# A change to a kernel

A Trainium2 kernel in Tile for eight cores. Each change is traced through the code before it is run; then its result is given, and at the end why.

## The inputs

From the reference program:

~~~python
D_MODEL = 1024
BATCH = 1
SEQ = 256
DEPTH = 1
MEM_LEN = 256
D_RNN = D_MODEL
LRU_HEADS = 16
LRU_HEAD_DIM = D_RNN // LRU_HEADS
LRU_CONV = 4
LRU_C = 8.0
D_CONV = D_MODEL
CONF_KERNEL = 31
N_BRANCH = 2
D_IN = 2 * D_RNN + 2 * D_CONV + N_BRANCH * D_MODEL
XA_HEADS = 4
XA_HEAD_DIM = D_MODEL // XA_HEADS
N_EXPERTS = 32
TOP_K = 4
D_EXPERT = D_MODEL
SWIGLU_ALPHA = 1.702
SWIGLU_LIMIT = 7.0
MOE_BLOCK = 256
NORM_EPS = 1e-5
kernel_name = "hybrid_rglru_conformer_xattn_moe_encoder"
~~~

The reference program's inputs, by name, type and shape, before any split over the cores:

~~~text
x: bfloat16 [1, 256, 1024]
mem: bfloat16 [1, 256, 1024]
norm_mix_g: bfloat16 [1, 1024]
w_in: bfloat16 [1, 1024, 6144]
b_branch_gate: bfloat16 [1, 2, 1024]
lru_conv_w: bfloat16 [1, 4, 1024]
lru_conv_b: bfloat16 [1, 1024]
lru_w_a: bfloat16 [1, 2, 16, 64, 64]
lru_b_a: bfloat16 [1, 2, 1024]
lru_w_i: bfloat16 [1, 2, 16, 64, 64]
lru_b_i: bfloat16 [1, 2, 1024]
lru_lambda: bfloat16 [1, 2, 1024]
w_rnn_out: bfloat16 [1, 1024, 1024]
conf_dw_w: bfloat16 [1, 31, 1024]
conf_dw_b: bfloat16 [1, 1024]
conf_ln_g: bfloat16 [1, 1024]
conf_ln_b: bfloat16 [1, 1024]
w_conf_out: bfloat16 [1, 1024, 1024]
w_out: bfloat16 [1, 1024, 1024]
norm_xa_g: bfloat16 [1, 1024]
norm_mem_g: bfloat16 [1, 1024]
xa_w_q: bfloat16 [1, 1024, 1024]
xa_w_kv: bfloat16 [1, 1024, 2048]
xa_w_o: bfloat16 [1, 1024, 1024]
norm_ffn_g: bfloat16 [1, 1024]
router_w: bfloat16 [1, 1024, 32]
router_b: bfloat16 [1, 32]
exp_w_up: bfloat16 [1, 32, 1024, 2048]
exp_b_up: bfloat16 [1, 32, 2048]
exp_w_down: bfloat16 [1, 32, 1024, 1024]
exp_b_down: bfloat16 [1, 32, 1024]
final_norm_g: bfloat16 [1024]
~~~

## The kernel

This version passes the check below.

~~~python
import concourse.bass as bass
from concourse import mybir
BF = mybir.dt.bfloat16
F32 = mybir.dt.float32
I32 = mybir.dt.int32
AF = mybir.ActivationFunctionType
ALU = mybir.AluOpType
AX = mybir.AxisListType
ALL = ("core_a", "core_b", "hbm")
RG = [list(range(8))]
EPS = 1e-5
DEBUG = ""
NRING = 6
SLOT = 4096
NTMP = 10
CAP = 64
def input_shard_spec():
    col = (None, None, ALL)
    return {
        "b_branch_gate": col,
        "lru_conv_w": col,
        "lru_conv_b": (None, ALL),
        "lru_w_a": (None, None, ALL, None, None),
        "lru_b_a": col,
        "lru_w_i": (None, None, ALL, None, None),
        "lru_b_i": col,
        "lru_lambda": col,
        "w_rnn_out": col,
        "conf_dw_w": col,
        "conf_dw_b": (None, ALL),
        "conf_ln_g": (None, ALL),
        "conf_ln_b": (None, ALL),
        "w_conf_out": col,
        "w_out": col,
        "norm_xa_g": (None, ALL),
        "xa_w_q": (None, None, ("core_a", "core_b")),
        "xa_w_o": col,
        "norm_ffn_g": (None, ALL),
        "router_w": (None, ALL, None),
        "exp_w_up": (None, ALL, None, None),
        "exp_b_up": (None, ALL, None),
        "exp_w_down": (None, ALL, None, None),
        "exp_b_down": (None, ALL, None),
        "final_norm_g": (ALL,),
    }
def kernel(tc, ins, outs):
    nc = tc.nc
    V, S, G, T = nc.vector, nc.scalar, nc.gpsimd, nc.tensor
    out = outs[0]
    def dep(a, b):
        tc.add_manual_dep(
            a.ins, b.ins.name,
            mybir.DependencyInfo(mybir.DependencyClass.Sync, mybir.DependencyReason.DATA),
            reason="bounded load queue")
    with tc.sbuf_pool(name="cst", bufs=1) as cp, tc.sbuf_pool(name="tmp", bufs=NTMP) as tp, tc.sbuf_pool(name="big", bufs=1) as bp:
        names = [0]
        def sb(shape, dt=F32, pool=cp):
            names[0] += 1
            return pool.tile(shape, dt, name=f"t{names[0]}")
        def tmp(shape, dt=F32):
            return tp.tile(shape, dt, name="tmp")
        def at(off, shape, dt=BF):
            names[0] += 1
            return bp.tile(shape, dt, name=f"b{names[0]}", offset=int(off))
        BX = 0
        M1 = [24832 + i * SLOT for i in range(9)]
        M2 = [24832 + (9 + i) * SLOT for i in range(7)]
        M3 = [24832 + (16 + i) * SLOT for i in range(4)]
        RS = [24832 + (20 + i) * SLOT for i in range(NRING)]
        st_sb, stg = sb([128, 4]), sb([128, 8, 4])
        yr, yrg = sb([128, 512], BF), at(M3[0], [128, 8, 512])
        sl, slg = [sb([128, 256], BF) for _ in range(2)], [at(M3[2 + a], [128, 8, 256]) for a in range(2)]
        x2p, x2g = [sb([128, 97]) for _ in range(2)], [sb([128, 8, 97]) for _ in range(2)]
        rec = [sb([128, 8, 128], BF) for _ in range(2)]
        x3p, x3g = [sb([128, 65]) for _ in range(2)], [sb([128, 8, 65]) for _ in range(2)]
        mgo, x1p, oo = ([sb([128, w], d) for _ in range(2)] for w, d in ((256, BF), (129, F32), (256, BF)))
        ident = sb([128, 128], BF)
        G.memset(ident[:], 0.0)
        G.affine_select(out=ident[:], in_=ident[:], compare_op=ALU.not_equal, fill=1.0, base=0,
                        pattern=[[-1, 128]], channel_multiplier=1)
        mhalf = sb([128, 4])
        V.memset(mhalf[:], -0.5)
        pid = nc.sync.partition_id()
        xt = at(M1[3], [128, 2, 1024])
        nc.sync.dma_start(out=xt[:], in_=ins["x"][0].rearrange("(a p) f -> p a f", p=128))
        R0, R1, R2 = sb([8, 128], BF), sb([50, 128], BF), sb([7, 128], BF)
        row = {}
        n = 0
        for nm, ap, cnt, eng in (
            ("gmix", ins["norm_mix_g"][0].rearrange("(k p) -> k p", p=128), 8, R0),
            ("dw", ins["conf_dw_w"][0], 31, R1),
            ("cw", ins["lru_conv_w"][0], 4, R1), ("cb", ins["lru_conv_b"][:, :], 1, R1),
            ("lam", ins["lru_lambda"][0], 2, R1), ("ba", ins["lru_b_a"][0], 2, R1), ("bi", ins["lru_b_i"][0], 2, R1),
            ("gmem", ins["norm_mem_g"][0].rearrange("(k p) -> k p", p=128), 8, R1),
            ("db", ins["conf_dw_b"][:, :], 1, 0), ("lg", ins["conf_ln_g"][:, :], 1, 0),
            ("lb", ins["conf_ln_b"][:, :], 1, 0), ("bg", ins["b_branch_gate"][0], 2, 0),
            ("gxa", ins["norm_xa_g"][:, :], 1, 0), ("gff", ins["norm_ffn_g"][:, :], 1, 0),
        ):
            n = {"dw": 8, "db": 60}.get(nm, n)
            row[nm] = (n, cnt, ap)
            if eng:
                n0 = n - (0 if eng is R0 else 8)
                S.dma_start(out=eng[n0:n0 + cnt, :], in_=ap)
            if nm == "cb":
                S.activation(sb([128, 1])[:], mhalf[:, 0:1], AF.Tanh)
            n += cnt
        def small(*nms):
            for nm in nms:
                n, c, ap = row[nm]
                nc.sync.dma_start(out=R2[n - 60:n - 60 + c, :], in_=ap)
        wbd = at(M1[6] + 8960, [128, 4, 128])
        G.memset(wbd[:], 0.0)
        def gatew(gi, nm):
            for h in range(2):
                nc.sync.dma_start(
                    out=wbd[h * 64:(h + 1) * 64, gi:gi + 2, h * 64:(h + 1) * 64],
                    in_=ins[nm][0, :, h].rearrange("z i j -> i z j"))
        wi = at(M1[0], [128, 6, 8, 128])
        wv_in = ins["w_in"][0].rearrange("(k p) (s f) -> p s k f", p=128, s=6)
        def load_wi(s):
            nc.sync.dma_start(out=wi[:, s], in_=wv_in[:, s, :, bass.ds(pid * 128, 128)])
        load_wi(3)
        load_wi(2)
        gatew(0, "lru_w_a")
        load_wi(0)
        gatew(2, "lru_w_i")
        memt = at(M2[0], [128, 2, 1024])
        nc.sync.dma_start(out=memt[:], in_=ins["mem"][0].rearrange("(a p) f -> p a f", p=128))
        load_wi(1)
        small("db", "lg")
        load_wi(4)
        small("lb", "bg")
        load_wi(5)
        small("gxa", "gff")
        pidv = nc.vector.partition_id()
        def colw(nm, off):
            t = at(off, [128, 8, 128])
            nc.sync.dma_start(out=t[:], in_=ins[nm][0].rearrange("(k p) f -> p k f", p=128))
            return t
        rw, rbr, fgr, bup, bdn = sb([128, 32], BF), sb([1, 32], BF), sb([1, 128], BF), sb([64, 128], BF), sb([4, 1024], BF)
        wrnn = colw("w_rnn_out", M2[3])
        nc.sync.dma_start(out=rw[:], in_=ins["router_w"][0])
        kvv = ins["xa_w_kv"][0].rearrange("(k p) f -> p k f", p=128)
        wk, wv, wq = at(M2[5], [128, 8, 256]), sb([128, 8, 128], BF), at(M2[6], [128, 8, 256])
        nc.sync.dma_start(out=wk[:], in_=kvv[:, :, bass.ds((pid // 2) * 256, 256)])
        nc.sync.dma_start(out=rbr[:], in_=ins["router_b"][:, :])
        nc.sync.dma_start(out=wv[:], in_=kvv[:, :, bass.ds(pid * 128 + 1024, 128)])
        nc.sync.dma_start(out=fgr[:], in_=ins["final_norm_g"][:].rearrange("(o f) -> o f", o=1))
        wcf = colw("w_conf_out", M2[3] + 2048)
        nc.sync.dma_start(out=bup[:], in_=ins["exp_b_up"][0].rearrange("e (f p) -> (e f) p", p=128))
        wout = colw("w_out", M2[4])
        nc.sync.dma_start(out=bdn[:], in_=ins["exp_b_down"][0])
        nc.sync.dma_start(out=wq[:], in_=ins["xa_w_q"][0].rearrange("(k p) f -> p k f", p=128))
        wo = colw("xa_w_o", M2[4] + 2048)
        after = [None]
        order = RS + [M1[6], M1[7], M1[8]] + M1[0:6] + [M2[0]] + M3 + [M2[3], M2[1], M2[2], M2[5], M2[6], M2[4]]
        cnt = [0]
        def wtile():
            cnt[0] += 1
            return at(order[(cnt[0] - 1) % len(order)], [128, 2, 1024])
        def stream(t, src):
            for h in range(2):
                d = nc.sync.dma_start(out=t[:, h], in_=src[h])
                if after[0] is not None:
                    dep(d, after[0])
        sched = [("u", 0), ("u", 1), ("d", 0), ("u", 2), ("d", 1), ("u", 3), ("d", 2), ("d", 3)]
        bank = {"u": [[] for _ in range(4)], "d": [[] for _ in range(4)]}
        srcs = []
        for kind, e in sched:
            for k in range(8 if kind == "u" else 4):
                if kind == "u":
                    src = ins["exp_w_up"][0, e, k * 128:(k + 1) * 128, :]
                    srcs.append((kind, e, [src[:, 0:1024], src[:, 1024:2048]]))
                else:
                    src = ins["exp_w_down"][0, e, k * 256:(k + 1) * 256, :]
                    srcs.append((kind, e, [src[0:128, :], src[128:256, :]]))
        done, freed = [0], [0]
        def stream_to(n_):
            while done[0] < min(n_, len(srcs)):
                t = wtile()
                kind, e, src = srcs[done[0]]
                stream(t, src)
                bank[kind][e].append(t)
                done[0] += 1
        def burst(n_, ins_=None):
            after[0] = ins_
            stream_to(done[0] + n_)
            after[0] = None
        def used():
            freed[0] += 1
            stream_to(freed[0] + len(order))
        stream_to(NRING)
        identf = sb([128, 128])
        V.tensor_copy(identf[:], ident[:])
        tri = sb([128, 128], BF)
        G.memset(tri[:], 1.0)
        G.affine_select(out=tri[:], in_=tri[:], compare_op=ALU.is_ge, fill=0.0, base=0,
                        pattern=[[1, 128]], channel_multiplier=-1)
        io_i = sb([128, CAP], I32)
        G.iota(io_i[:], pattern=[[1, CAP]], base=1, channel_multiplier=0)
        onesb = sb([128, 128], BF)
        V.memset(onesb[:], 1.0)
        onesf = sb([128, 128])
        V.memset(onesf[:], 1.0)
        iot = sb([128, CAP], BF)
        V.tensor_copy(iot[:], io_i[:])
        vpad = sb([128, 2, 286], BF)
        V.memset(vpad[:], 0.0)
        xpad = sb([128, 2, 259], BF)
        V.memset(xpad[:], 0.0)
        cc_cm = tc.collective(replica_groups=RG, shared_outs=[t[:] for t in (stg, yrg, *slg)], sems=4)
        cc = cc_cm.__enter__()
        sem = list(cc.sems)
        H = [slice(a * 128, (a + 1) * 128) for a in range(2)]
        def split(dst, src):
            S.copy(dst[:, 0], src)
            return V.tensor_tensor(dst[:, 1], src, dst[:, 0], op=ALU.subtract)
        def gather(dst, src):
            s = sem.pop()
            nd = len(dst.shape)
            inc = cc.remote_dma_broadcast_einops(dst[:], src[:], remote_sem=s, repeat="R p f -> S p R f")
            cc.wait_inc(s, inc, acquire=[dst[:]])
        def pow_m05(dst, src, n_):
            G.tensor_tensor(dst, src, mhalf[:, 0:n_], op=ALU.pow)
        def rstd_of(ss, n_=2):
            t = sb([128, n_])
            r = sb([128, n_])
            V.tensor_scalar(t[:], ss, 1.0 / 1024, EPS, op0=ALU.mult, op1=ALU.add)
            pow_m05(r[:], t[:], n_)
            return r
        fin_dbg = []
        psU_cm = tc.psum_pool(name="psU", bufs=1)
        pu2 = psU_cm.__enter__()
        psA_cm = tc.psum_pool(name="psA", bufs=6)
        pp = psA_cm.__enter__()
        def ps(shape, dt=F32):
            return pp.tile(shape, dt, name="ps")
        def mm(o, l, r, i, n_):
            T.matmul(o, l, r, start=(i == 0), stop=(i == n_ - 1))
        wrm = sb([128, 512], BF)
        V.memset(wrm[:], 0.0)
        pw = ps([128, 512])
        vec = sb([128, 96])
        def rows(R, n, lo):
            p = ps([128, n], BF)
            T.transpose(p[:], R[:], ident[0:n, 0:n])
            V.tensor_copy(vec[:, lo:lo + n], p[:])
        def vc(nm, i=0, w=1):
            return vec[:, row[nm][0] + i:row[nm][0] + i + w]
        hvec = sb([128, 96])
        def hv(nm, i=0, w=1):
            return hvec[:, row[nm][0] + i:row[nm][0] + i + w]
        vecb, hident, dg = sb([128, 64], BF), sb([128, 128], BF), at(M1[6], [128, 35, 128])
        sp, ch, nch = sb([128, 2]), sb([128, 2]), sb([128, 2])
        bro, rwf = sb([128, 160]), sb([128, 32])
        rb, fg = bro[:, 0:32], bro[:, 32:160]
        def prep_vectors():
            V.tensor_scalar(hident[:], ident[:], 0.5, None, op0=ALU.mult)
            V.tensor_copy(vecb[:, 0:58], vec[:, 0:58])
            V.tensor_scalar(hvec[:, 0:58], vec[:, 0:58], 0.5, None, op0=ALU.mult)
            d0 = row["dw"][0] + 16
            G.tensor_tensor(dg[:, 16:31], hident[:].unsqueeze(1).to_broadcast([128, 15, 128]),
                            vecb[:, d0:d0 + 15].unsqueeze(2).to_broadcast([128, 15, 128]), op=ALU.mult)
        def taps(js):
            for j in js:
                V.tensor_scalar(dg[:, j], hident[:], vc("dw", j), None, op0=ALU.mult)
        def taps4():
            V.tensor_tensor(dg[:, 31:35], identf[:].unsqueeze(1).to_broadcast([128, 4, 128]),
                            vc("cw", 0, 4).unsqueeze(2).to_broadcast([128, 4, 128]), op=ALU.mult)
        def prep_lambda():
            u0, u1, u2, u3 = sb([128, 2]), sb([128, 2]), sb([128, 2]), sb([128, 2])
            V.tensor_scalar(u0[:], vc("lam", 0, 2), -1.0, None, op0=ALU.mult)
            V.tensor_tensor(u0[:], u0[:], vc("lam", 0, 2), op=ALU.max)
            S.activation(u1[:], u0[:], AF.Exp, scale=-1.0)
            yield
            V.tensor_scalar(u2[:], u1[:], 1.0, None, op0=ALU.add)
            S.activation(u3[:], u2[:], AF.Ln)
            yield
            V.tensor_scalar(u0[:], u2[:], -1.0, None, op0=ALU.add)
            V.tensor_tensor(u0[:], u1[:], u0[:], op=ALU.subtract)
            V.reciprocal(u2[:], u2[:])
            V.tensor_tensor(u0[:], u0[:], u2[:], op=ALU.mult)
            V.tensor_tensor(u3[:], u3[:], u0[:], op=ALU.add)
            V.tensor_scalar(u0[:], vc("lam", 0, 2), -1.0, 0.0, op0=ALU.mult, op1=ALU.max)
            V.tensor_tensor(sp[:], u0[:], u3[:], op=ALU.add)
            V.tensor_scalar(ch[:], sp[:], -4.0, None, op0=ALU.mult)
            V.tensor_scalar(nch[:], sp[:], 4.0, None, op0=ALU.mult)
            yield
        def prep_rows():
            pb = ps([128, 160])
            T.matmul(pb[:, 0:32], onesb[0:1, :], rbr[:], start=True, stop=True)
            T.matmul(pb[:, 32:160], onesb[0:1, :], fgr[:], start=True, stop=True)
            V.tensor_copy(bro[:], pb[:])
            V.tensor_copy(rwf[:], rw[:])
        def norm_stats(src):
            ss = sb([128, 2])
            junk, jv = tmp([128, 1024], BF), tmp([128, 1024], BF)
            V.tensor_tensor_reduce(out=jv[:], in0=src[:, 1], in1=src[:, 1], scale=1.0, scalar=0.0, op0=ALU.mult, op1=ALU.add, accum_out=ss[:, 1:2])
            S.activation(junk[:], src[:, 0], AF.Square, accum_out=ss[:, 0:1])
            return ss
        def norm_T(src, bs):
            pq = {b: ps([128, 2, 256], BF) for b in bs}
            for b in bs:
                for i in range(2):
                    for a in range(2):
                        k = 2 * b + i
                        T.transpose(pq[b][:, i, a * 128:(a + 1) * 128], src[:, a, k * 128:(k + 1) * 128], ident[:])
            return pq
        def norm_split(pq, gname, o):
            for b in pq:
                for i in range(2):
                    S.activation(o[:, 2 * b + i, 0], pq[b][:, i], AF.Copy, scale=vc(gname, 2 * b + i))
                for i in range(2):
                    kk = 2 * b + i
                    V.scalar_tensor_tensor(o[:, kk, 1], pq[b][:, i], vc(gname, kk), o[:, kk, 0], op0=ALU.mult, op1=ALU.subtract)
        def bcast_rows(cols):
            w = cols.shape[1]
            p = ps([128, w * 128])
            for j in range(w):
                T.matmul(p[:, j * 128:(j + 1) * 128], cols[:, j:j + 1].to_broadcast([128, 128]), identf[:], start=True, stop=True)
            return p
        ET = mybir.EngineType
        order_cm = tc.manual_schedule(engines={ET.PE, ET.DVE, ET.Activation})
        order_cm.__enter__()
        ssx = norm_stats(xt)
        hT = at(M1[4], [128, 8, 2, 256])
        def warm(n):
            p = ps([128, 512])
            for _ in range(n):
                T.matmul(p[:], wrm[:, 0:128], wrm[:], start=True, stop=True)
        warm(4)
        ph = norm_T(xt, range(4))
        rows(R0, 8, 0)
        warm(4)
        rows(R1, 50, 8)
        rx = rstd_of(ssx[:])
        prep_vectors()
        norm_split(ph, "gmix", hT)
        lam_steps = prep_lambda()
        next(lam_steps)
        rbc = sb([128, 256])
        def zacc(p, s, lo=0, hi=16):
            for i in range(lo, hi):
                mm(p[:], wi[:, s, i // 2], hT[:, i // 2, i % 2], i, 16)
        def zout(p):
            o = tmp([128, 256])
            V.tensor_tensor(o[:], p[:], rbc[:], op=ALU.mult)
            return o
        pzg = ps([128, 256])
        zacc(pzg, 3)
        prb = bcast_rows(rx)
        next(lam_steps)
        S.copy(rbc[:], prb[:])
        taps(range(0, 6))
        zg = zout(pzg)
        pzv = ps([128, 256])
        zacc(pzv, 2)
        thg = tmp([128, 256])
        S.activation(thg[:], zg[:], AF.Tanh, scale=0.5)
        taps(range(6, 14))
        zv = zout(pzv)
        vf = tmp([128, 256])
        V.scalar_tensor_tensor(vf[:], thg[:], 1.0, zv[:], op0=ALU.add, op1=ALU.mult)
        pzr = ps([128, 256])
        zacc(pzr, 0)
        split(vpad[:, :, 15:271], vf[:])
        taps(range(14, 16))
        taps4()
        next(lam_steps)
        zr = zout(pzr)
        split(xpad[:, :, 2:258], zr[:])
        pc, pxc = ps([128, 256]), ps([128, 256])
        xc, xcs = sb([128, 256]), sb([128, 2, 256], BF)
        def conv(lo, hi):
            for j in range(lo, hi):
                mm(pc[:], dg[:, j // 2], vpad[:, j % 2, j // 2:j // 2 + 256], j, 62)
        mT = at(M2[1], [128, 8, 2, 256])
        norm_split(norm_T(memt, (0, 1)), "gmem", mT)
        conv(0, 16)
        for i in range(8):
            mm(pxc[:], dg[:, 31 + i // 2], xpad[:, i % 2, i // 2:i // 2 + 256], i, 8)
        V.tensor_scalar(xc[:], pxc[:], vc("cb"), None, op0=ALU.add)
        split(xcs, xc[:])
        norm_split(norm_T(memt, (2, 3)), "gmem", mT)
        conv(16, 26)
        pr, pi = ps([128, 2, 256]), ps([128, 2, 256])
        for pz, w0 in ((pr, 0), (pi, 2)):
            for z in range(2):
                for q in range(2):
                    mm(pz[:, z], wbd[:, w0 + z], xcs[:, q], q, 2)
        conv(26, 62)
        ssm = sb([128, 2])
        mjunk = tmp([128, 1024], BF)
        for a in range(2):
            V.tensor_tensor_reduce(out=mjunk[:], in0=memt[:, a], in1=memt[:, a], scale=1.0, scalar=0.0, op0=ALU.mult, op1=ALU.add, accum_out=ssm[:, a:a + 1])
        mr = rstd_of(ssm[:])
        thr, thi = tmp([128, 2, 256]), tmp([128, 2, 256])
        av, qv = tmp([128, 2, 256]), tmp([128, 2, 256])
        for z in range(2):
            S.activation(thr[:, z], pr[:, z], AF.Tanh, scale=0.5, bias=hv("ba", z))
        for z in range(2):
            S.activation(av[:, z], thr[:, z], AF.Exp, scale=ch[:, z:z + 1], bias=ch[:, z:z + 1])
        for z in range(2):
            S.activation(qv[:, z], thr[:, z], AF.Tanh, scale=nch[:, z:z + 1], bias=nch[:, z:z + 1])
        for z in range(2):
            S.activation(thi[:, z], pi[:, z], AF.Tanh, scale=0.5, bias=hv("bi", z))
        a2, uu = tmp([128, 2, 256]), tmp([128, 2, 256])
        G.tensor_tensor(a2[:], av[:], av[:], op=ALU.mult)
        for z in range(2):
            V.scalar_tensor_tensor(uu[:, z], thi[:, z], 1.0, xc[:], op0=ALU.add, op1=ALU.mult)
        V.scalar_tensor_tensor(a2[:], a2[:], 1.0, qv[:], op0=ALU.add, op1=ALU.mult)
        S.activation(a2[:], a2[:], AF.Sqrt)
        V.scalar_tensor_tensor(uu[:], uu[:], 0.5, a2[:], op0=ALU.mult, op1=ALU.mult)
        hf, hb = tmp([128, 256]), tmp([128, 258])
        V.tensor_tensor_scan(hf[:], av[:, 0], uu[:, 0], 0.0, op0=ALU.mult, op1=ALU.add)
        rows(R2, 7, 60)
        c2 = sb([128, 2, 256])
        V.tensor_scalar(c2[:, 0], pc[:], vc("db"), None, op0=ALU.add)
        S.activation(c2[:, 1], c2[:, 0], AF.Square)
        V.tensor_tensor_scan(hb[:, 256:0:-1], av[:, 1, ::-1], uu[:, 1, ::-1], 0.0, op0=ALU.mult, op1=ALU.add)
        G.tensor_tensor(hf[:], hf[:], hb[:, 1:257], op=ALU.add)
        V.tensor_scalar(hvec[:, 60:67], vec[:, 60:67], 0.5, None, op0=ALU.mult)
        pzgr = ps([128, 256])
        zacc(pzgr, 1, 0, 8)
        pst = ps([128, 4])
        for a in range(2):
            for q in range(2):
                T.matmul(pst[:, 2 * q + a:2 * q + a + 1], c2[:, q, a * 128:(a + 1) * 128], onesf[:, 0:1], start=True, stop=True)
        zacc(pzgr, 1, 8, 16)
        sent = V.tensor_copy(st_sb[:], pst[:])
        gather(stg, st_sb)
        burst(3, sent)
        zgr = zout(pzgr)
        sg, tg, ge = tmp([128, 256]), tmp([128, 256]), tmp([128, 256])
        S.activation(sg[:], zgr[:], AF.Square)
        V.tensor_scalar(sg[:], sg[:], 0.044715, 1.0, op0=ALU.mult, op1=ALU.add)
        V.tensor_tensor(sg[:], sg[:], zgr[:], op=ALU.mult)
        S.activation(tg[:], sg[:], AF.Tanh, scale=0.7978845608028654)
        tg0, tg1 = sb([128, 256]), sb([128, 256])
        pz0, pz1 = ps([128, 256]), ps([128, 256])
        zacc(pz0, 4)
        zacc(pz1, 5)
        xo = sb([128, 2, 128], BF)
        V.tensor_copy(xo[:], xt[:, :, bass.ds(pidv * 128, 128)])
        pxo = ps([128, 256], BF)
        for a in range(2):
            T.transpose(pxo[:, H[a]], xo[:, a], ident[:])
        xT = sb([128, 256])
        S.copy(xT[:], pxo[:])
        tot = sb([128, 4])
        mv, ab, mq = sb([128, 4]), sb([128, 4]), sb([128, 2])
        V.scalar_tensor_tensor(ge[:], tg[:], 1.0, zgr[:], op0=ALU.add, op1=ALU.mult)
        V.tensor_reduce(tot[:], stg[:].rearrange("p r s -> p s r"), axis=AX.X, op=ALU.add)
        V.tensor_scalar(mv[:], tot[:], 1.0 / 1024, None, op0=ALU.mult)
        V.tensor_tensor(mq[:], mv[:, 0:2], mv[:, 0:2], op=ALU.mult)
        V.tensor_tensor(mq[:], mv[:, 2:4], mq[:], op=ALU.subtract)
        V.tensor_scalar(mq[:], mq[:], 0.0, EPS, op0=ALU.max, op1=ALU.add)
        pow_m05(ab[:, 0:2], mq[:], 2)
        V.scalar_tensor_tensor(hf[:], ge[:], 0.5, hf[:], op0=ALU.mult, op1=ALU.mult)
        V.scalar_tensor_tensor(ab[:, 2:4], mv[:, 0:2], -1.0, ab[:, 0:2], op0=ALU.mult, op1=ALU.mult)
        sent = split(yr[:].rearrange("p (h t) -> p h t", h=2), hf[:])
        gather(yrg, yr)
        pab = bcast_rows(ab)
        z0 = zout(pz0)
        S.activation(tg0[:], z0[:], AF.Tanh, scale=0.5, bias=hv("bg", 0))
        cn, thn = tmp([128, 256]), tmp([128, 256])
        V.tensor_tensor(cn[:], c2[:, 0], pab[:, 0:256], op=ALU.mult)
        V.tensor_tensor(cn[:], cn[:], pab[:, 256:512], op=ALU.add)
        S.activation(thn[:], cn[:], AF.Tanh, scale=hv("lg"), bias=hv("lb"))
        V.tensor_scalar(cn[:], cn[:], hv("lg"), hv("lb"), op0=ALU.mult, op1=ALU.add)
        for a in range(2):
            V.scalar_tensor_tensor(cn[:, H[a]], thn[:, H[a]], 1.0, cn[:, H[a]], op0=ALU.add, op1=ALU.mult)
            sent = split(sl[a][:].rearrange("p (h t) -> p h t", h=2), cn[:, H[a]])
            gather(slg[a], sl[a])
        burst(2, sent)
        z1 = zout(pz1)
        S.activation(tg1[:], z1[:], AF.Tanh, scale=0.5, bias=hv("bg", 1))
        KT, Vm, mbs = sb([128, 2, 256]), sb([128, 2, 128]), sb([128, 256])
        def keys(dt):
            p = ps([128, 256])
            for k in range(16):
                mm(p[:], wk[:, k // 2, dt * 128:(dt + 1) * 128], mT[:, k // 2, k % 2], k, 16)
            V.tensor_tensor(KT[:, dt], p[:], mbs[:], op=ALU.mult)
        def values():
            for mt in range(2):
                p = ps([128, 128])
                for k in range(16):
                    mm(p[:], mT[:, k // 2, k % 2, mt * 128:(mt + 1) * 128], wv[:, k // 2], k, 16)
                S.mul(Vm[:, mt], p[:], mr[:, mt:mt + 1])
        mbc = bcast_rows(mr)
        S.copy(mbs[:], mbc[:])
        keys(0)
        prep_rows()
        def mm2(o, w, x, a=None):
            for k in range(16):
                c = (k % 2) * 256 if a is None else (k % 2) * 128
                mm(o[:], w[:, k // 2], x[:, k // 2, c:c + (256 if a is None else 128)], k, 16)
        pya = ps([128, 256])
        mm2(pya, wrnn, yrg)
        V.scalar_tensor_tensor(tg0[:], tg0[:], 1.0, pya[:], op0=ALU.add, op1=ALU.mult)
        cc_cm.__exit__(None, None, None)
        mg, og = ([at(M + a * SLOT, [128, 8, 256]) for a in range(2)] for M in (BX, BX + 8192))
        x1g = [at(BX + 16384 + a * 4128, [128, 8, 129], F32) for a in range(2)]
        cc_cm = tc.collective(replica_groups=RG, shared_outs=[t[:] for t in (*mg, *x1g, *og, *x2g, *rec, *x3g)], sems=12)
        cc = cc_cm.__enter__()
        sem = list(cc.sems)
        def merge(a):
            p = ps([128, 128])
            mm2(p, wcf, slg[a], a)
            V.scalar_tensor_tensor(tg1[:, H[a]], tg1[:, H[a]], 1.0, p[:], op0=ALU.add, op1=ALU.mult)
            V.tensor_tensor(tg0[:, H[a]], tg0[:, H[a]], tg1[:, H[a]], op=ALU.add)
            sent = split(mgo[a][:].rearrange("p (h t) -> p h t", h=2), tg0[:, H[a]])
            gather(mg[a], mgo[a])
            return sent
        merge(0)
        sent = merge(1)
        burst(2, sent)
        keys(1)
        values()
        x1T, x1s, sq1 = sb([128, 256]), tmp([128, 256]), tmp([128, 256])
        for a in range(2):
            p = ps([128, 128])
            mm2(p, wout, mg[a], a)
            V.scalar_tensor_tensor(x1T[:, H[a]], p[:], 0.5, xT[:, H[a]], op0=ALU.mult, op1=ALU.add)
            S.activation(sq1[:, H[a]], x1T[:, H[a]], AF.Square)
            V.tensor_scalar(x1s[:, H[a]], x1T[:, H[a]], vc("gxa"), None, op0=ALU.mult)
            split(x1p[a][:, 0:128].bitcast(BF).rearrange("p (h t) -> p h t", h=2), x1s[:, H[a]])
            pss = ps([128, 1])
            T.matmul(pss[:], sq1[:, H[a]], onesf[:, 0:1], start=True, stop=True)
            sent = V.tensor_copy(x1p[a][:, 128:129], pss[:])
            gather(x1g[a], x1p[a])
        burst(8, sent)
        qT, psc, sc1, Pf, PT, po = ([None] * 2 for _ in range(6))
        def q_mm(a):
            qT[a] = sb([128, 2, 128])
            pq = [ps([128, 128]) for _ in range(2)]
            for dt in range(2):
                for k in range(16):
                    mm(pq[dt][:], wq[:, k // 2, dt * 128:(dt + 1) * 128], x1g[a][:, k // 2, (k % 2) * 64:(k % 2) * 64 + 64].bitcast(BF), k, 16)
                (S.copy if dt else V.tensor_copy)(qT[a][:, dt], pq[dt][:])
        def q_scale(a):
            t1 = sb([128, 1])
            V.tensor_reduce(t1[:], x1g[a][:, :, 128:129].rearrange("p r s -> p s r"), axis=AX.X, op=ALU.add)
            rs1 = rstd_of(t1[:], 1)
            sc1[a] = sb([128, 1])
            V.tensor_scalar(sc1[a][:], rs1[:], 1.0 / 16, None, op0=ALU.mult)
        def scores(a):
            psc[a] = ps([128, 256])
            for dt in range(2):
                mm(psc[a][:], qT[a][:, dt], KT[:, dt], dt, 2)
        def softmax(a):
            mx, nb, sm, ri = (sb([128, 1]) for _ in range(4))
            Pf[a] = tmp([128, 256])
            V.tensor_reduce(mx[:], psc[a][:], axis=AX.X, op=ALU.max)
            V.scalar_tensor_tensor(nb[:], mx[:], -1.0, sc1[a][:], op0=ALU.mult, op1=ALU.mult)
            S.activation(Pf[a][:], psc[a][:], AF.Exp, scale=sc1[a][:], bias=nb[:], accum_out=sm[:])
            yield
            V.reciprocal(ri[:], sm[:])
            dri = sb([128, 128])
            V.tensor_scalar(dri[:], identf[:], ri[:], None, op0=ALU.mult)
            yield dri
        def probs_T(a, dri):
            ppt = ps([128, 2, 128])
            for mt in range(2):
                T.matmul(ppt[:, mt], Pf[a][:, mt * 128:(mt + 1) * 128], dri[:], start=True, stop=True)
            PT[a] = sb([128, 2, 128])
            V.tensor_copy(PT[a][:], ppt[:])
        def out_mm(a):
            po[a] = ps([128, 128])
            for mt in range(2):
                mm(po[a][:], Vm[:, mt], PT[a][:, mt], mt, 2)
        def out_send(a):
            sent = split(oo[a][:].rearrange("p (h t) -> p h t", h=2), po[a][:])
            gather(og[a], oo[a])
            return sent
        q_mm(0)
        q_scale(0)
        scores(0)
        sm0, sm1 = softmax(0), softmax(1)
        next(sm0)
        q_mm(1)
        d0 = next(sm0)
        probs_T(0, d0)
        scores(1)
        q_scale(1)
        next(sm1)
        out_mm(0)
        out_send(0)
        d1 = next(sm1)
        probs_T(1, d1)
        out_mm(1)
        sent = out_send(1)
        burst(1, sent)
        x2T, xgf, xgb, sq2 = sb([128, 256]), tmp([128, 256]), sb([128, 256], BF), tmp([128, 256])
        for a in range(2):
            p = ps([128, 128])
            mm2(p, wo, og[a], a)
            V.tensor_tensor(x2T[:, H[a]], p[:], x1T[:, H[a]], op=ALU.add)
            V.tensor_scalar(xgf[:, H[a]], x2T[:, H[a]], vc("gff"), None, op0=ALU.mult)
            S.activation(sq2[:, H[a]], x2T[:, H[a]], AF.Square)
            S.activation(xgb[:, H[a]], x2T[:, H[a]], AF.Copy, scale=vc("gff"))
            pxl, ptx = ps([128, 33]), ps([128, 128], BF)
            T.matmul(pxl[:, 0:32], xgf[:, H[a]], rwf[:], start=True, stop=True)
            T.matmul(pxl[:, 32:33], sq2[:, H[a]], onesf[:, 0:1], start=True, stop=True)
            T.transpose(ptx[:], xgb[:, H[a]], ident[:])
            V.tensor_copy(x2p[a][:, 64:97], pxl[:])
            sent = V.tensor_copy(x2p[a][:, 0:64].bitcast(BF), ptx[:])
            gather(x2g[a], x2p[a])
        burst(len(order) - done[0], sent)
        order_cm.__exit__(None, None, None)
        pxt = ps([128, 2, 128])
        for a in range(2):
            T.transpose(pxt[:, a], x2T[:, H[a]], identf[:])
        x2tok = sb([128, 2, 128])
        S.copy(x2tok[:], pxt[:])
        lgt, m8, msk, ex = sb([128, 2, 32]), sb([128, 2, 8]), sb([128, 2, 32]), sb([128, 2, 32])
        nm, es, ei, rs2 = sb([128, 2]), sb([128, 2]), sb([128, 2]), [None] * 2
        gate, mo, gatef = sb([128, 2, 4], BF), sb([128, 2, 4], BF), sb([128, 2, 4])
        posm = sb([128, 2, 4])
        Sel, SelW = at(BX + 16384, [128, 2, 4, CAP]), at(BX + 17408, [128, 2, 4, CAP])
        hg = at(BX, [128, 8, 4 * CAP])
        pgat = [ps([128, 2, 4 * CAP]) for _ in range(4)]
        for a in range(2):
            s2, t2 = sb([128, 1]), sb([128, 32])
            V.tensor_reduce(s2[:], x2g[a][:, :, 96:97].rearrange("p r s -> p s r"), axis=AX.X, op=ALU.add)
            rs2[a] = rstd_of(s2[:], 1)
            V.tensor_reduce(t2[:], x2g[a][:, :, 64:96].rearrange("p r s -> p s r"), axis=AX.X, op=ALU.add)
            V.scalar_tensor_tensor(lgt[:, a], t2[:], rs2[a][:], rb, op0=ALU.mult, op1=ALU.add)
            V.max(m8[:, a], lgt[:, a])
            V.tensor_scalar(msk[:, a], lgt[:, a], m8[:, a, 3:4], None, op0=ALU.is_ge)
            V.tensor_copy(mo[:, a], msk[:, a, bass.ds(pidv * 4, 4)])
            ppos = ps([128, 4])
            if a:
                T.matmul(ppos[:], onesb[:], mo[:, 0], start=True, stop=False)
            T.matmul(ppos[:], tri[:], mo[:, a], start=(a == 0), stop=True)
            V.tensor_tensor(posm[:, a], ppos[:], mo[:, a], op=ALU.mult)
            for e in range(4):
                V.tensor_scalar(Sel[:, a, e], iot[:], posm[:, a, e:e + 1], rs2[a][:], op0=ALU.is_equal, op1=ALU.mult)
            for k in range(8):
                T.matmul(pgat[k // 2][:, k % 2], x2g[a][:, k, 0:64].bitcast(BF), Sel[:, a].rearrange("p e c -> p (e c)"),
                         start=(a == 0 and k % 2 == 0), stop=(a == 1 and k % 2 == 1))
                if a and k % 2:
                    (V.tensor_copy if k % 4 == 1 else S.copy)(hg[:, k - 1:k + 1], pgat[k // 2][:])
        for a in range(2):
            V.tensor_scalar(nm[:, a:a + 1], m8[:, a, 0:1], -1.0, None, op0=ALU.mult)
            S.activation(ex[:, a], lgt[:, a], AF.Exp, bias=nm[:, a:a + 1])
        V.tensor_tensor(ex[:], ex[:], msk[:], op=ALU.mult)
        V.tensor_reduce(es[:], ex[:], axis=AX.X, op=ALU.add)
        V.reciprocal(ei[:], es[:])
        for a in range(2):
            V.tensor_scalar(gatef[:, a], ex[:, a, bass.ds(pidv * 4, 4)], ei[:, a:a + 1], None, op0=ALU.mult)
        V.tensor_copy(gate[:], gatef[:])
        for a in range(2):
            for e in range(4):
                V.tensor_scalar(SelW[:, a, e], iot[:], posm[:, a, e:e + 1], gatef[:, a, e:e + 1], op0=ALU.is_equal, op1=ALU.mult)
        gT, SWT = sb([4, 256], BF), at(BX + 18432, [128, 2, 256])
        def gate_T():
            pgt, psw = ps([4, 256], BF), ps([128, 2, 256], BF)
            for a in range(2):
                T.transpose(pgt[:, H[a]], gate[:, a], ident[:])
                for q in range(2):
                    T.transpose(psw[:, q, H[a]], SelW[:, a, 2 * q:2 * q + 2].rearrange("p e c -> p (e c)"), ident[:])
            V.tensor_copy(gT[:], pgt[:])
            S.copy(SWT[:], psw[:])
        acts = [None] * 4
        def up(e):
            pg = pu2.tile([128, 8, CAP], F32, name="pg")
            pu = pu2.tile([128, 8, CAP], F32, name="pu")
            def reg(f):
                return (pg if f < 8 else pu)[:, f % 8]
            for f in range(16):
                T.matmul(reg(f), bup[:], ident[0:64, e * 16 + f:e * 16 + f + 1].to_broadcast([64, CAP]), start=(f % 8 == 0), stop=False)
            for k in range(8):
                w = wts[k][:].rearrange("p a b -> p (a b)")
                for f in range(16):
                    T.matmul(reg(f), w[:, f * 128:(f + 1) * 128], hg[:, k, e * CAP:(e + 1) * CAP], start=False, stop=(k == 7 and f % 8 == 7))
                used()
            g1, th, u1, t1_ = (tmp([128, 8, CAP]) for _ in range(4))
            if e < 2:
                act = tmp([128, 8, CAP], BF)[:]
            else:
                acts[e] = at(BX + (6144, 20480)[e - 2], [128, 8, 2 * CAP])
                act = acts[e][:, :, (e - 2) * CAP:(e - 1) * CAP]
                G.memset(acts[e][:, :, (3 - e) * CAP:(4 - e) * CAP], 0.0)
            if e < 2:
                acts[e] = act
            V.tensor_scalar(g1[:], pg[:], 7.0, None, op0=ALU.min)
            S.activation(th[:], g1[:], AF.Tanh, scale=0.851)
            V.tensor_scalar(u1[:], pu[:], 7.0, -7.0, op0=ALU.min, op1=ALU.max)
            V.scalar_tensor_tensor(t1_[:], th[:], 1.0, g1[:], op0=ALU.add, op1=ALU.mult)
            V.scalar_tensor_tensor(act, u1[:], 1.0, t1_[:], op0=ALU.add, op1=ALU.mult)
        ysb = at(BX + 4096, [128, 8, 2, CAP])
        def down(e):
            py = pb2.tile([128, 8, CAP], F32, name="py")
            for f in range(8):
                w = wts[f // 2][:, f % 2]
                for c in range(8):
                    T.matmul(py[:, c], w[:, c * 128:(c + 1) * 128], acts[e][:, f], start=(f == 0 and c == 0), stop=(f == 7 and c == 7))
                if f % 2:
                    used()
            V.tensor_scalar(ysb[:, :, e], py[:], 0.5, None, op0=ALU.mult)
        def add(y, w, last=False):
            for a in range(2):
                for h in range(2):
                    T.matmul(acc[a][h][:], w[:, H[a]], y[:, h * 512:(h + 1) * 512], start=False, stop=last)
        def combine():
            pt = pb2.tile([128, 8, 128], BF, name="pt")
            for c in range(8):
                T.transpose(pt[:, c], ysb[:, c].rearrange("p e s -> p (e s)"), ident[:])
            y = at(BX + 8192, [128, 1024])
            S.copy(y[:], pt[:].rearrange("p c s -> p (c s)"))
            return y
        pl = []
        def down_pair(e):
            if e == 2:
                pl.extend(pb2.tile([128, 512], F32, name=nm) for nm in ("py", "pt"))
            for f in range(8):
                w = wts[f // 2][:, f % 2]
                for h in range(2):
                    T.matmul(pl[h][:], acts[e][:, f], w[:, h * 512:(h + 1) * 512], start=(e == 2 and f == 0), stop=(e == 3 and f == 7))
                if f % 2:
                    used()
            if e == 3:
                y = at(BX + 10240, [128, 1024])
                S.mul(y[:, 0:512], pl[0][:], 0.5)
                V.tensor_scalar(y[:, 512:1024], pl[1][:], 0.5, None, op0=ALU.mult)
                add(y, SWT[:, 1], True)
        for kind, e in sched:
            wts = bank[kind][e]
            if kind == "u":
                up(e)
                if e == 0:
                    gate_T()
                    psA_cm.__exit__(None, None, None)
                    psB_cm = tc.psum_pool(name="psB", bufs=1, reuse_waits="tile")
                    pb2 = psB_cm.__enter__()
                    acc = [[pb2.tile([128, 512], F32, name=f"acc{a}{h}") for h in range(2)] for a in range(2)]
                    for a in range(2):
                        for h in range(2):
                            T.matmul(acc[a][h][:], gT[:, H[a]], bdn[:, h * 512:(h + 1) * 512], start=True, stop=False)
            elif e < 2:
                down(e)
                if e == 1:
                    y01 = combine()
            else:
                down_pair(e)
                if e == 2:
                    add(y01, SWT[:, 0])
        epst, dum = sb([128, 1]), sb([128, 1])
        V.memset(epst[:], EPS)
        S.activation(dum[:], acts[3][:, 0, CAP:CAP + 1], AF.Copy)
        S.activation(dum[:], epst[:], AF.Sqrt)
        part = [at(BX + 4096 + a * 2048, [128, 1024]) for a in range(2)]
        ot = [at(BX + a * 2048, [128, 1024]) for a in range(2)]
        x3, ss3, jk, t3 = sb([128, 2, 128]), sb([128, 2]), sb([128, 128]), sb([128, 2])
        for a in range(2):
            S.copy(part[a][:, 0:512], acc[a][0][:])
            V.tensor_copy(part[a][:, 512:1024], acc[a][1][:])
            sm_ = sem.pop()
            inc = cc.remote_dma_broadcast_einops(rec[a][:], part[a][:], remote_sem=sm_, rearrange="R p (S c) -> S p R c")
            cc.wait_inc(sm_, inc, acquire=[rec[a][:]])
        pwm = pb2.tile([128, 512], F32, name="py")
        for _ in range(8):
            T.matmul(pwm[:], wrm[:, 0:128], wrm[:], start=True, stop=True)
        for a in range(2):
            pf = pu2.tile([128, 128], F32, name="pg" if a else "pu")
            for r in range(8):
                mm(pf[:], ident[:], rec[a][:, r], r, 8)
            V.tensor_tensor(x3[:, a], pf[:], x2tok[:, a], op=ALU.add)
            S.activation(jk[:], x3[:, a], AF.Square, accum_out=ss3[:, a:a + 1])
            V.tensor_tensor(x3p[a][:, 0:64].bitcast(BF), x3[:, a], fg, op=ALU.mult)
            V.tensor_copy(x3p[a][:, 64:65], ss3[:, a:a + 1])
            gather(x3g[a], x3p[a])
        for a in range(2):
            V.tensor_reduce(t3[:, a:a + 1], x3g[a][:, :, 64:65].rearrange("p r s -> p s r"), axis=AX.X, op=ALU.add)
            S.activation(t3[:, a:a + 1], t3[:, a:a + 1], AF.Sqrt, scale=1.0 / 1024, bias=epst[:])
            V.reciprocal(t3[:, a:a + 1], t3[:, a:a + 1])
            V.tensor_scalar(ot[a][:].rearrange("p (r c) -> p r c", r=8), x3g[a][:, :, 0:64].bitcast(BF), t3[:, a:a + 1], None, op0=ALU.mult)
        for a in range(2):
            nc.sync.dma_start(out=out[0, a * 128:(a + 1) * 128, :], in_=ot[a][:])
        psB_cm.__exit__(None, None, None)
        psU_cm.__exit__(None, None, None)
        cc_cm.__exit__(None, None, None)
~~~

## The check

Each version is built for the chip and then run in the instruction-level simulator with its race detector on. The run must end, and the outputs must be finite and agree with the reference within bounds. A version can fail by a data race, a semaphore race, a deadlock, NaN or inf, wrong values, a read of memory that it has not written, or a refusal by the build. The simulator fills memory that was never written with NaN and refuses most reads of bytes that still belong to an earlier tile. Tile gives a tile its slot at its first write; tiles of one tag take their slots in the order in which the code first writes them, while other ready work may be reordered; a deadlock over slots is found when the kernel is built.

## Change 1, to the kernel above

~~~diff
--- before.py
+++ after.py
@@ -73,7 +73,7 @@
         x2p, x2g = [sb([128, 97]) for _ in range(2)], [sb([128, 8, 97]) for _ in range(2)]
         rec = [sb([128, 8, 128], BF) for _ in range(2)]
         x3p, x3g = [sb([128, 65]) for _ in range(2)], [sb([128, 8, 65]) for _ in range(2)]
-        mgo, x1p, oo = ([sb([128, w], d) for _ in range(2)] for w, d in ((256, BF), (129, F32), (256, BF)))
+        mgo, x1p, oo = ([sb([128, w], BF) for _ in range(2)] for w in (256, 258, 256))
         ident = sb([128, 128], BF)
         G.memset(ident[:], 0.0)
         G.affine_select(out=ident[:], in_=ident[:], compare_op=ALU.not_equal, fill=1.0, base=0,
@@ -133,6 +133,8 @@
         load_wi(5)
         small("gxa", "gff")
         pidv = nc.vector.partition_id()
+        half = nc.tensor.partition_id() % 2
+        halfv = pidv % 2
         def colw(nm, off):
             t = at(off, [128, 8, 128])
             nc.sync.dma_start(out=t[:], in_=ins[nm][0].rearrange("(k p) f -> p k f", p=128))
@@ -141,10 +143,10 @@
         wrnn = colw("w_rnn_out", M2[3])
         nc.sync.dma_start(out=rw[:], in_=ins["router_w"][0])
         kvv = ins["xa_w_kv"][0].rearrange("(k p) f -> p k f", p=128)
-        wk, wv, wq = at(M2[5], [128, 8, 256]), sb([128, 8, 128], BF), at(M2[6], [128, 8, 256])
+        wk, wv, wq = at(M2[5], [128, 8, 256]), sb([128, 8, 256], BF), at(M2[6], [128, 8, 256])
         nc.sync.dma_start(out=wk[:], in_=kvv[:, :, bass.ds((pid // 2) * 256, 256)])
         nc.sync.dma_start(out=rbr[:], in_=ins["router_b"][:, :])
-        nc.sync.dma_start(out=wv[:], in_=kvv[:, :, bass.ds(pid * 128 + 1024, 128)])
+        nc.sync.dma_start(out=wv[:], in_=kvv[:, :, bass.ds((pid // 2) * 256 + 1024, 256)])
         nc.sync.dma_start(out=fgr[:], in_=ins["final_norm_g"][:].rearrange("(o f) -> o f", o=1))
         wcf = colw("w_conf_out", M2[3] + 2048)
         nc.sync.dma_start(out=bup[:], in_=ins["exp_b_up"][0].rearrange("e (f p) -> (e f) p", p=128))
@@ -208,7 +210,11 @@
         V.memset(vpad[:], 0.0)
         xpad = sb([128, 2, 259], BF)
         V.memset(xpad[:], 0.0)
-        cc_cm = tc.collective(replica_groups=RG, shared_outs=[t[:] for t in (stg, yrg, *slg)], sems=4)
+        mg, og = ([at(M + a * SLOT, [128, 8, 256]) for a in range(2)] for M in (BX, BX + 8192))
+        x1g = at(BX + 16384, [128, 2, 8, 258])
+        cc_cm = tc.collective(replica_groups=RG, sems=16,
+                              shared_outs=[t[:] for t in (stg, yrg, *slg, *mg)] + [x1g[:, a] for a in range(2)]
+                              + [t[:] for t in (*og, *x2g, *rec, *x3g)])
         cc = cc_cm.__enter__()
         sem = list(cc.sems)
         H = [slice(a * 128, (a + 1) * 128) for a in range(2)]
@@ -217,9 +223,9 @@
             return V.tensor_tensor(dst[:, 1], src, dst[:, 0], op=ALU.subtract)
         def gather(dst, src):
             s = sem.pop()
-            nd = len(dst.shape)
-            inc = cc.remote_dma_broadcast_einops(dst[:], src[:], remote_sem=s, repeat="R p f -> S p R f")
-            cc.wait_inc(s, inc, acquire=[dst[:]])
+            dst = dst[:]
+            inc = cc.remote_dma_broadcast_einops(dst, src[:], remote_sem=s, repeat="R p f -> S p R f")
+            cc.wait_inc(s, inc, acquire=[dst])
         def pow_m05(dst, src, n_):
             G.tensor_tensor(dst, src, mhalf[:, 0:n_], op=ALU.pow)
         def rstd_of(ss, n_=2):
@@ -475,7 +481,7 @@
         burst(2, sent)
         z1 = zout(pz1)
         S.activation(tg1[:], z1[:], AF.Tanh, scale=0.5, bias=hv("bg", 1))
-        KT, Vm, mbs = sb([128, 2, 256]), sb([128, 2, 128]), sb([128, 256])
+        KT, Vm, mbs = sb([128, 2, 256]), sb([128, 2, 256]), sb([128, 256])
         def keys(dt):
             p = ps([128, 256])
             for k in range(16):
@@ -483,7 +489,7 @@
             V.tensor_tensor(KT[:, dt], p[:], mbs[:], op=ALU.mult)
         def values():
             for mt in range(2):
-                p = ps([128, 128])
+                p = ps([128, 256])
                 for k in range(16):
                     mm(p[:], mT[:, k // 2, k % 2, mt * 128:(mt + 1) * 128], wv[:, k // 2], k, 16)
                 S.mul(Vm[:, mt], p[:], mr[:, mt:mt + 1])
@@ -498,12 +504,6 @@
         pya = ps([128, 256])
         mm2(pya, wrnn, yrg)
         V.scalar_tensor_tensor(tg0[:], tg0[:], 1.0, pya[:], op0=ALU.add, op1=ALU.mult)
-        cc_cm.__exit__(None, None, None)
-        mg, og = ([at(M + a * SLOT, [128, 8, 256]) for a in range(2)] for M in (BX, BX + 8192))
-        x1g = [at(BX + 16384 + a * 4128, [128, 8, 129], F32) for a in range(2)]
-        cc_cm = tc.collective(replica_groups=RG, shared_outs=[t[:] for t in (*mg, *x1g, *og, *x2g, *rec, *x3g)], sems=12)
-        cc = cc_cm.__enter__()
-        sem = list(cc.sems)
         def merge(a):
             p = ps([128, 128])
             mm2(p, wcf, slg[a], a)
@@ -524,78 +524,51 @@
             V.scalar_tensor_tensor(x1T[:, H[a]], p[:], 0.5, xT[:, H[a]], op0=ALU.mult, op1=ALU.add)
             S.activation(sq1[:, H[a]], x1T[:, H[a]], AF.Square)
             V.tensor_scalar(x1s[:, H[a]], x1T[:, H[a]], vc("gxa"), None, op0=ALU.mult)
-            split(x1p[a][:, 0:128].bitcast(BF).rearrange("p (h t) -> p h t", h=2), x1s[:, H[a]])
+            split(x1p[a][:, 0:256].rearrange("p (h t) -> p h t", h=2), x1s[:, H[a]])
             pss = ps([128, 1])
             T.matmul(pss[:], sq1[:, H[a]], onesf[:, 0:1], start=True, stop=True)
-            sent = V.tensor_copy(x1p[a][:, 128:129], pss[:])
-            gather(x1g[a], x1p[a])
-        burst(8, sent)
-        qT, psc, sc1, Pf, PT, po = ([None] * 2 for _ in range(6))
-        def q_mm(a):
-            qT[a] = sb([128, 2, 128])
-            pq = [ps([128, 128]) for _ in range(2)]
-            for dt in range(2):
-                for k in range(16):
-                    mm(pq[dt][:], wq[:, k // 2, dt * 128:(dt + 1) * 128], x1g[a][:, k // 2, (k % 2) * 64:(k % 2) * 64 + 64].bitcast(BF), k, 16)
-                (S.copy if dt else V.tensor_copy)(qT[a][:, dt], pq[dt][:])
-        def q_scale(a):
-            t1 = sb([128, 1])
-            V.tensor_reduce(t1[:], x1g[a][:, :, 128:129].rearrange("p r s -> p s r"), axis=AX.X, op=ALU.add)
-            rs1 = rstd_of(t1[:], 1)
-            sc1[a] = sb([128, 1])
-            V.tensor_scalar(sc1[a][:], rs1[:], 1.0 / 16, None, op0=ALU.mult)
-        def scores(a):
-            psc[a] = ps([128, 256])
-            for dt in range(2):
-                mm(psc[a][:], qT[a][:, dt], KT[:, dt], dt, 2)
-        def softmax(a):
-            mx, nb, sm, ri = (sb([128, 1]) for _ in range(4))
-            Pf[a] = tmp([128, 256])
-            V.tensor_reduce(mx[:], psc[a][:], axis=AX.X, op=ALU.max)
-            V.scalar_tensor_tensor(nb[:], mx[:], -1.0, sc1[a][:], op0=ALU.mult, op1=ALU.mult)
-            S.activation(Pf[a][:], psc[a][:], AF.Exp, scale=sc1[a][:], bias=nb[:], accum_out=sm[:])
-            yield
-            V.reciprocal(ri[:], sm[:])
-            dri = sb([128, 128])
-            V.tensor_scalar(dri[:], identf[:], ri[:], None, op0=ALU.mult)
-            yield dri
-        def probs_T(a, dri):
-            ppt = ps([128, 2, 128])
+            sent = V.tensor_copy(x1p[a][:, 256:258].bitcast(F32), pss[:])
+            gather(x1g[:, a], x1p[a])
+        burst(5, sent)
+        q_t, PT, Pf = sb([128, 2, 128]), sb([128, 2, 128]), tmp([128, 256])
+        mx, nb, sm, ri, t1, sc1 = (sb([128, 1]) for _ in range(6))
+        dri = sb([128, 128])
+        pq = [ps([128, 128]) for _ in range(2)]
+        for dt in range(2):
+            for k in range(16):
+                mm(pq[dt][:], wq[:, k // 2, dt * 128:(dt + 1) * 128],
+                   x1g[:, bass.ds(half, 1), k // 2, (k % 2) * 128:(k % 2) * 128 + 128].rearrange("p o t -> p (o t)"), k, 16)
+            (S.copy if dt else V.tensor_copy)(q_t[:, dt], pq[dt][:])
+        V.tensor_reduce(t1[:], x1g[:, bass.ds(halfv, 1), :, 256:258].bitcast(F32).rearrange("p o r s -> p (o s) r"), axis=AX.X, op=ALU.add)
+        rs1 = rstd_of(t1[:], 1)
+        V.tensor_scalar(sc1[:], rs1[:], 1.0 / 16, None, op0=ALU.mult)
+        psc = ps([128, 256])
+        for dt in range(2):
+            mm(psc[:], q_t[:, dt], KT[:, dt], dt, 2)
+        V.tensor_reduce(mx[:], psc[:], axis=AX.X, op=ALU.max)
+        V.scalar_tensor_tensor(nb[:], mx[:], -1.0, sc1[:], op0=ALU.mult, op1=ALU.mult)
+        S.activation(Pf[:], psc[:], AF.Exp, scale=sc1[:], bias=nb[:], accum_out=sm[:])
+        V.reciprocal(ri[:], sm[:])
+        V.tensor_scalar(dri[:], identf[:], ri[:], None, op0=ALU.mult)
+        ppt = ps([128, 2, 128])
+        for mt in range(2):
+            T.matmul(ppt[:, mt], Pf[:, mt * 128:(mt + 1) * 128], dri[:], start=True, stop=True)
+            (S.copy if mt else V.tensor_copy)(PT[:, mt], ppt[:, mt])
+        for dt in range(2):
+            po = ps([128, 128])
             for mt in range(2):
-                T.matmul(ppt[:, mt], Pf[a][:, mt * 128:(mt + 1) * 128], dri[:], start=True, stop=True)
-            PT[a] = sb([128, 2, 128])
-            V.tensor_copy(PT[a][:], ppt[:])
-        def out_mm(a):
-            po[a] = ps([128, 128])
-            for mt in range(2):
-                mm(po[a][:], Vm[:, mt], PT[a][:, mt], mt, 2)
-        def out_send(a):
-            sent = split(oo[a][:].rearrange("p (h t) -> p h t", h=2), po[a][:])
-            gather(og[a], oo[a])
-            return sent
-        q_mm(0)
-        q_scale(0)
-        scores(0)
-        sm0, sm1 = softmax(0), softmax(1)
-        next(sm0)
-        q_mm(1)
-        d0 = next(sm0)
-        probs_T(0, d0)
-        scores(1)
-        q_scale(1)
-        next(sm1)
-        out_mm(0)
-        out_send(0)
-        d1 = next(sm1)
-        probs_T(1, d1)
-        out_mm(1)
-        sent = out_send(1)
+                mm(po[:], Vm[:, mt, dt * 128:(dt + 1) * 128], PT[:, mt], mt, 2)
+            sent = split(oo[dt][:].rearrange("p (h t) -> p h t", h=2), po[:])
+            gather(og[dt], oo[dt])
         burst(1, sent)
+        pw_ = [ps([128, 128]) for _ in range(2)]
+        for dt in range(2):
+            for a in range(2):
+                for j in range(8):
+                    mm(pw_[a][:], wo[:, j // 2 * 2 + dt], og[dt][:, j // 2 * 2 + a, (j % 2) * 128:(j % 2) * 128 + 128], dt * 8 + j, 16)
         x2T, xgf, xgb, sq2 = sb([128, 256]), tmp([128, 256]), sb([128, 256], BF), tmp([128, 256])
         for a in range(2):
-            p = ps([128, 128])
-            mm2(p, wo, og[a], a)
-            V.tensor_tensor(x2T[:, H[a]], p[:], x1T[:, H[a]], op=ALU.add)
+            V.tensor_tensor(x2T[:, H[a]], pw_[a][:], x1T[:, H[a]], op=ALU.add)
             V.tensor_scalar(xgf[:, H[a]], x2T[:, H[a]], vc("gff"), None, op0=ALU.mult)
             S.activation(sq2[:, H[a]], x2T[:, H[a]], AF.Square)
             S.activation(xgb[:, H[a]], x2T[:, H[a]], AF.Copy, scale=vc("gff"))
~~~

### Trace

1. The hunks in diff order.
 - `x1p`: two tiles of 258 bf16 in place of 129 fp32.
 - `half` and `halfv`: parity values on PE and DVE.
 - `wv`: [128, 8, 256] bf16, loaded at `(pid // 2) * 256 + 1024`.
 - One collective with `sems=16` from the start. It lists stg, yrg, slg, mg, two slices of one `x1g` tile, og, x2g, rec and x3g.
 - `gather` slices its destination once.
 - `Vm` and the PSUM tile in `values` become 256 wide. The second collective is removed.
 - `x1p` is filled at 0:256 and 256:258, and `burst(8)` becomes `burst(5)`.
 - Attention runs once per core, on one token half with the full 256-wide head.
 - The `wo` product uses two banks, `pw_`.

2. Bytes of `x1p` and `x1g`. Each `x1p` is 258·2 = 516 B, as 129·4 was. `x1g` is 2·8·258·2 = 8256 B at 16384, ending at 24640, below M1[0] = 24832. mg covers 0..8192 and og 8192..16384, so the three are disjoint. The fp32 word of row r in half a lies at 16384 + 4128a + 516r + 512. Every term is divisible by 4, so it meets the element-alignment rule of the Trainium skill's SBUF page.

3. Are mg, og and x1g placed too early over something live? Nothing is placed at BX before the collective: `xt`, `wi`, `hT`, `dg`, `memt`, `mT` and the ring start at 24832 or above. The BX users `Sel` and `hg` are first written after the x2 exchange, when mg, x1g and og have been read. Closed.

4. Semaphores. Pops: stg 1, yrg 1, sl 2, mg 2, x1g 2, og 2, x2g 2, rec 2, x3g 2, total 16. This matches `sems=16` and the old 4 + 12. Each gather pops its own semaphore, in the same order on every core, and none is reused. The removed exit and entry returned 4 and took 12. No wait can be met by another gather.

5. Could the longer collective hold M3 and starve the weight ring? `order` has 6+3+6+1+4+6 = 26 entries, with M3 at indices 16..19. Ring fills go 6, 9, 11, 13, then 18 by `burst(5)`, 19 by `burst(1)`, and `burst(len(order) - done[0], sent)` adds 7 to reach 26. Indices 16 and 17 replace yrg, last read by `mm2(pya, wrnn, yrg)`. Indices 18 and 19 replace slg, last read in `merge`. Would a shared output stay held until exit? In the starting code `hg` is placed over mg while their collective is still open, and `up` needs `hg` before the exit; that version builds, so a listed tile is released by its accessors. Peers' writes into yrg and slg are complete by `wait_inc` before those reads. The last seven entries cover wrnn/wcf, mT, wk, wq and wout/wo, all issued after the `pw_` reads. No cycle.

6. SBUF total, counting the constant pool with 32 B padding.
 - Through `oo`: 21216. Through the row tiles and the dummy tanh output: 22304.
 - rw, rbr, fgr, bup, bdn add 2688 and `wv` 4096: 29088.
 - identf through xpad: 33216. Through rwf: 36256. Through xcs: 39552.
 - Through xT and the statistics: 45408. KT, Vm, mbs add 5120: 50528.
 - x1T, q_t, PT, six scalars, dri, rs1: 54368. Through x2tok: 56928.
 - Routing tiles: 58432. gT, epst, dum and the tail: 60608.
 
 Big pool: 24832 + 26·4096 = 131328. tmp: 10·2048 = 20480. Sum: 212416 against about 212,800, leaving about 400 B. The change adds 2048 + 1024 and removes 1024 + 1024 + 512 + 8·32, net +256. It fits, narrowly, if the builder's limit is about that.

7. Head and token mapping. `wq` is already sharded four ways, by pair, and K uses `(pid // 2) * 256`. V now takes the same head's columns; the last pair reads 1792..2048, in bounds. With pid 5, half = 1 and the head is 2: q reads tokens 128..255, scores use all 256 memory rows, and `Vm[:, mt, dt * 128:(dt + 1) * 128]` gives dims 128dt..128dt+127.

8. Does the output product match? After the gather, `og[dt][:, R]` holds head R//2, dims 128dt+p, tokens of half R%2. The matching `wo` block is k = 2·(R//2) + dt. For a = 0, dt = 0: j = 0 uses wo[0] and og[0][0], j = 1 the residue; j = 4 uses wo[4] and og[0][4]. For a = 1, dt = 1, j = 7: wo[7] and og[1][7] residue. Head 3, half 1 is rank 7, correct. Indices run 0..15 per bank, with one start and one stop, and `pw_` are two tiles padded to separate banks, so interleaving clears no bits of the other group. Values agree.

9. Dynamic reads. `x1g[:, bass.ds(half, 1), k // 2, ...]` has a value from PE's own `partition_id`, and it is used as the moving operand; `halfv` is used on DVE. Each is on its own engine. The access is [128, 1, 128] folded to [128, 128], with one partition step in dim 0. Could the read pass before the gather of the chosen half? The range spans both slices, and each slice is named in an `acquire`, so the read follows both. The statistics read bitcasts [128, 1, 8, 2] to a last dim of 1, then groups two size-1 dims in `(o s)`, leaving [128, 1, 8] reduced to [128, 1]. Strides 2064 and 258 are even, so the bitcast divides. Whether the builder bitcasts a register offset is not shown; the offset is a multiple of 2064 plus 256, hence even.

10. PSUM around `ppt`. Matmul mt=0, DVE copy of `ppt[:, 0]`, matmul mt=1, ACT copy of `ppt[:, 1]`, all in one bank. Could ACT and DVE collide? The Trainium skill's PSUM page makes any two engines in one bank and quadrant a collision. Same-bank accesses of two engines within one tile are serialized, so the second matmul follows the DVE read and ACT follows the matmul. The second start clears only bits, and half 0 has been read. The rest is closed.

11. PSUM slots. In PE order: pq two, psc, ppt, po, po, `pw_` two, then pxl and ptx twice. At most pw_, pxl and ptx, six in all, are live late on; po is freed by `split`, which precedes `pw_` in DVE order and does not wait on it. The og wait lies between and depends only on sends already issued. One `Pf` replaces two, so tmp pressure falls. No slot cycle.

12. First reads. `x1p` 0:256 is written by `split` and 256:258 by `V.tensor_copy(x1p[a][:, 256:258].bitcast(F32), pss[:])`, both before the gather. `q_t`, both halves of `PT`, all of `Vm` and `sc1` are written before use. No unwritten byte is sent.

13. Weighing. No certain fault was met. The riskiest new access is the dynamic `x1g` read, closed by `cc.wait_inc(s, inc, acquire=[dst])` on both slices; remaining doubt lies in the builder's handling of its bitcast and fold, and in the margin of about 400 B. The forecast is a pass.

Verdict before the run: it passes the check (chance of passing: 74 in 100).

### Result

The version produced NaN or inf.

~~~text
concourse.bass_interp.WorkerFailure: Worker process crashed during simulation: 4 (exit code 1), 5 (exit code 1), 6 (exit code 1)
Worker 4 raised bass_rust.NonfiniteError: t21_123 has 2 nan elements, 0.006056201550387597%
(The other workers' errors are in this exception's `raised`, and on stderr.)
~~~

## Trying a fix

The message reports 2 NaN elements in `t21_123`. Counting `sb` and `at` names gives t21 = `x1p[0]`, and 2 / 0.00006056 = 33024 = 128·258, so the tile is judged as bf16. `V.tensor_copy(x1p[a][:, 256:258].bitcast(F32), pss[:])` puts an fp32 sum over two bf16 elements. The low one holds mantissa bits, which can spell a bf16 NaN although the sum is finite. The likely place of the check is the send in `gather(x1g[:, a], x1p[a])`. The change of `x1p` from F32 to BF set it off. The reverse packing is safe: a word of two finite bf16 values is a finite fp32, as in `x2p` and `x3p`. The repair makes both ends of the exchange F32. The declaration of `x1g` goes too, with bf16 views for `split` and the matmuls.

~~~diff
--- before.py
+++ after.py
@@ -74,5 +74,5 @@
         rec = [sb([128, 8, 128], BF) for _ in range(2)]
         x3p, x3g = [sb([128, 65]) for _ in range(2)], [sb([128, 8, 65]) for _ in range(2)]
-        mgo, x1p, oo = ([sb([128, w], BF) for _ in range(2)] for w in (256, 258, 256))
+        mgo, x1p, oo = ([sb([128, w], d) for _ in range(2)] for w, d in ((256, BF), (129, F32), (256, BF)))
         ident = sb([128, 128], BF)
         G.memset(ident[:], 0.0)
@@ -212,5 +212,5 @@
         V.memset(xpad[:], 0.0)
         mg, og = ([at(M + a * SLOT, [128, 8, 256]) for a in range(2)] for M in (BX, BX + 8192))
-        x1g = at(BX + 16384, [128, 2, 8, 258])
+        x1g = at(BX + 16384, [128, 2, 8, 129], F32)
         cc_cm = tc.collective(replica_groups=RG, sems=16,
                               shared_outs=[t[:] for t in (stg, yrg, *slg, *mg)] + [x1g[:, a] for a in range(2)]
@@ -525,10 +525,11 @@
             S.activation(sq1[:, H[a]], x1T[:, H[a]], AF.Square)
             V.tensor_scalar(x1s[:, H[a]], x1T[:, H[a]], vc("gxa"), None, op0=ALU.mult)
-            split(x1p[a][:, 0:256].rearrange("p (h t) -> p h t", h=2), x1s[:, H[a]])
+            split(x1p[a][:, 0:128].bitcast(BF).rearrange("p (h t) -> p h t", h=2), x1s[:, H[a]])
             pss = ps([128, 1])
             T.matmul(pss[:], sq1[:, H[a]], onesf[:, 0:1], start=True, stop=True)
-            sent = V.tensor_copy(x1p[a][:, 256:258].bitcast(F32), pss[:])
+            sent = V.tensor_copy(x1p[a][:, 128:129], pss[:])
             gather(x1g[:, a], x1p[a])
         burst(5, sent)
+        x1b = x1g[:].bitcast(BF)
         q_t, PT, Pf = sb([128, 2, 128]), sb([128, 2, 128]), tmp([128, 256])
         mx, nb, sm, ri, t1, sc1 = (sb([128, 1]) for _ in range(6))
@@ -538,7 +539,7 @@
             for k in range(16):
                 mm(pq[dt][:], wq[:, k // 2, dt * 128:(dt + 1) * 128],
-                   x1g[:, bass.ds(half, 1), k // 2, (k % 2) * 128:(k % 2) * 128 + 128].rearrange("p o t -> p (o t)"), k, 16)
+                   x1b[:, bass.ds(half, 1), k // 2, (k % 2) * 128:(k % 2) * 128 + 128].rearrange("p o t -> p (o t)"), k, 16)
             (S.copy if dt else V.tensor_copy)(q_t[:, dt], pq[dt][:])
-        V.tensor_reduce(t1[:], x1g[:, bass.ds(halfv, 1), :, 256:258].bitcast(F32).rearrange("p o r s -> p (o s) r"), axis=AX.X, op=ALU.add)
+        V.tensor_reduce(t1[:], x1g[:, bass.ds(halfv, 1), :, 128:129].rearrange("p o r s -> p (o s) r"), axis=AX.X, op=ALU.add)
         rs1 = rstd_of(t1[:], 1)
         V.tensor_scalar(sc1[:], rs1[:], 1.0 / 16, None, op0=ALU.mult)
~~~

Both ends of the exchange are now fp32 words, finite whenever the packed bf16 pairs and the sum are finite, so the false NaN pattern is no longer looked at. Each row stays 516 B and `x1g` 8256 B, so the space total does not move. The static bitcast comes before the dynamic index, whose stride is 2064 bf16 elements. The doubt left is that indexed view and the attention code after it, which the failed run may not have reached. A pass is likely. Chance of passing: 82 in 100.

The patched version passed the check.

The run confirms that fp32 declarations at both ends clear the NaN and that the bitcast view with its dynamic index builds and gives values within bounds; the patched version was not run on a chip. The patch only quiets the check: the bytes and the arithmetic are as before. It gives up nothing of the change except the bf16 declarations. No run tested `x1p` or `x1g` alone, so the need for each hunk is not proven.

## Why change 1 failed

Rule: where the simulator tests an operand that an instruction or a DMA reads for NaN, it does so under the dtype of the view through which it is read, which for the send of `src[:]` is the declared dtype. Of 65536 low-half patterns 254 are bf16 NaNs, so about 0.5 are expected in 128 rows. Before the change `(129, F32)` protected these lines.

Only the simulator's check objects, and by the code a chip would give the same values either way: the push has one dtype at both ends, the Trainium skill's DMA page makes plain copy the default and ties a cast to differing dtypes, and the matmuls never read columns 256:258.

The trace in hindsight. Step 12 handled the send: "256:258 by `V.tensor_copy(x1p[a][:, 256:258].bitcast(F32), pss[:])`". It asked only whether the bytes were written, not what they mean under the new declaration. Step 2 tested only sizes, placement and alignment, and step 9 placed the doubt in the bitcast of the dynamic read. Step 13 repeated that doubt, and its forecast of a pass was false. The patched version also combines a bitcast with a dynamic index on `x1g`, and passes.

The printed code showed the risk. The diff drops `(129, F32)`, and `gather` sends `src[:]`, the whole bf16 tile. The starting code holds its mixed payloads, `x1p`, `x2p` and `x3p`, in fp32 tiles and bitcasts the bf16 part, the direction that stays finite. Which rows fail depends on data, but an expected half NaN per tile, over two tiles on eight cores, made failure very likely.

Step 5's fill counts are right, but its list of the last seven entries names only the six in M2: `burst(5)` and `burst(1)` fill indices 13 to 18, so index 19, `M3[3]`, falls in the final seven. Its reads in `merge(1)` still come earlier, so the conclusion survives.

To carry over. When a change redeclares a tile that mixes dtypes, check every read under the dtype of its view, which is the declared dtype where there is no bitcast: an fp32 word seen as two bf16 can show NaN in its low half, while two finite bf16 seen as one fp32 cannot.
